# A change to a kernel

A Trainium2 kernel in raw Bass. Each change is traced through the code before it is run; then its result is given, and at the end why.

## The inputs

From the reference program:

~~~python
D_MODEL = 1024
BATCH = 1
SEQ = 256
DEPTH = 2
DEC_BATCH = 8
DEC_SEQ = 16
PAST_LEN = 128
CHUNK = 64
Q_BLOCK = 128
N_EVEN = (DEPTH + 1) // 2
N_ODD = DEPTH // 2
FOX_HEADS = 8
FOX_HD = 64
RET_HEADS = 4
RET_DK = 64
RET_DV = 128
ROPE_BASE = 10000.0
CONV_W = 31
CONV_CH = D_MODEL
N_GROUPS = 4
EXP_PER_GROUP = 8
TOP_K = 2
D_EXPERT = 256
EPS = 1e-6
FOX_W = FOX_HEADS * FOX_HD
RET_QK_W = RET_HEADS * RET_DK
RET_V_W = RET_HEADS * RET_DV
MIX_IN = 3 * FOX_W + FOX_HEADS + 2 * RET_QK_W + 2 * RET_V_W
MIX_OUT = FOX_W + RET_V_W
kernel_name = "hybrid_stream_encoder_step"
F32 = jnp.float32
_drawn_inputs = setup_inputs
def setup_inputs(seed: int = 0) -> dict:
    key = jax.random.key(seed)
    ks = list(jax.random.split(key, 32))
    def nrm(i, shape, scale):
        return scale * jax.random.normal(ks[i], shape, F32)
    return {
        'x_prompt': nrm(0, (BATCH, SEQ, D_MODEL), 1.0),
        'x_sample': nrm(1, (DEC_BATCH, DEC_SEQ, D_MODEL), 1.0),
        'cache_fox_k': nrm(2, (N_EVEN, DEC_BATCH, PAST_LEN, FOX_HEADS, FOX_HD), 1.0),
        'cache_fox_v': nrm(3, (N_EVEN, DEC_BATCH, PAST_LEN, FOX_HEADS, FOX_HD), 1.0),
        'cache_fox_logf': jax.nn.log_sigmoid(2.0 + nrm(4, (N_EVEN, DEC_BATCH, PAST_LEN, FOX_HEADS), 1.0)),
        'state_ret': nrm(5, (N_EVEN, DEC_BATCH, RET_HEADS, RET_DK, RET_DV), 0.5),
        'cache_conv': nrm(6, (N_ODD, DEC_BATCH, CONV_W - 1, CONV_CH), 0.5),
        'norm_mix': 1.0 + nrm(7, (DEPTH, D_MODEL), 0.02),
        'norm_ffn': 1.0 + nrm(8, (DEPTH, D_MODEL), 0.02),
        'w_in_mix': nrm(9, (N_EVEN, D_MODEL, MIX_IN), D_MODEL ** -0.5),
        'b_forget': 2.0 + nrm(10, (N_EVEN, FOX_HEADS), 0.5),
        'fox_q_gain': 1.0 + nrm(11, (N_EVEN, FOX_HD), 0.02),
        'fox_k_gain': 1.0 + nrm(12, (N_EVEN, FOX_HD), 0.02),
        'ret_gn_gain': 1.0 + nrm(13, (N_EVEN, RET_V_W), 0.02),
        'w_out_mix': nrm(14, (N_EVEN, MIX_OUT, D_MODEL), MIX_OUT ** -0.5),
        'w_pw1': nrm(15, (N_ODD, D_MODEL, 2 * CONV_CH), D_MODEL ** -0.5),
        'b_pw1': nrm(16, (N_ODD, 2 * CONV_CH), 0.02),
        'w_dw': nrm(17, (N_ODD, CONV_W, CONV_CH), CONV_W ** -0.5),
        'b_dw': nrm(18, (N_ODD, CONV_CH), 0.02),
        'conv_ln_g': 1.0 + nrm(19, (N_ODD, CONV_CH), 0.02),
        'conv_ln_b': nrm(20, (N_ODD, CONV_CH), 0.02),
        'w_pw2': nrm(21, (N_ODD, CONV_CH, D_MODEL), CONV_CH ** -0.5),
        'w_router_group': nrm(22, (DEPTH, D_MODEL, N_GROUPS), D_MODEL ** -0.5),
        'b_router_group': nrm(23, (DEPTH, N_GROUPS), 0.01),
        'w_router_expert': nrm(24, (DEPTH, D_MODEL, N_GROUPS * EXP_PER_GROUP), D_MODEL ** -0.5),
        'b_router_expert': nrm(25, (DEPTH, N_GROUPS * EXP_PER_GROUP), 0.01),
        'w_exp_gate': nrm(26, (DEPTH, N_GROUPS, EXP_PER_GROUP, D_MODEL, D_EXPERT), D_MODEL ** -0.5),
        'w_exp_up': nrm(27, (DEPTH, N_GROUPS, EXP_PER_GROUP, D_MODEL, D_EXPERT), D_MODEL ** -0.5),
        'w_exp_down': nrm(28, (DEPTH, N_GROUPS, EXP_PER_GROUP, D_EXPERT, D_MODEL), D_EXPERT ** -0.5),
    }
def setup_inputs(seed=0):
    import zlib
    import numpy as np
    out = dict(_drawn_inputs(seed))
    spreads = {}
    factors = {'fox_q_gain': 3.047, 'fox_k_gain': 3.114, 'conv_ln_b': 4.158}
    for name, (base, spread) in spreads.items():
        noise = np.random.default_rng([zlib.crc32(name.encode()), seed]).standard_normal(out[name].shape)
        drawn = base * np.exp(spread * noise) if base else spread * noise
        out[name] = __import__('jax').numpy.asarray(drawn.astype(out[name].dtype))
    for name, factor in factors.items():
        out[name] = (out[name] * factor).astype(out[name].dtype)
    return out
~~~

## The kernel

This version passes the check below. Parts that the changes do not touch are left out, as marked.

~~~python
import itertools
from contextlib import ExitStack
import numpy as np
import concourse.bass as bass
from concourse import mybir
F32 = mybir.dt.float32
F32R = mybir.dt.float32r
I32 = mybir.dt.int32
ALU = mybir.AluOpType
ACT = mybir.ActivationFunctionType
AXX = mybir.AxisListType.X
P = 128
D = 1024
KD = D // P
NT = 3
TOK = NT * P
SEQ, NS, LS, PAST = 256, 8, 16, 128
FH, FD = 8, 64
RH, RK, RV = 4, 64, 128
MIX = 3 * FH * FD + 2 * RH * RK + 2 * RH * RV
QO, KO, VO = 0, FH * FD, 2 * FH * FD
FF_COL = 3 * FH * FD
RQO = 3 * FH * FD
RVO = RQO + 2 * RH * RK
RGO = RVO + RH * RV
CONV_W, HIST = 31, 30
NG, EPG, NE, FE = 4, 8, 32, 256
# ... lines 28 to 34 stand in the diff
NEG = -1e30
NBLK = TOK // LS
PBLK = SEQ // LS
STRIP = 32
NSTRIP = P // STRIP
ROUNDS = 3
PE_TAPS = ROUNDS * NSTRIP
UNIT = 2048
LO, HI, SLOTS = 6, 12, 16
RINGS = ((12, 13, 14, 15, 0, 1, 6, 7, 8, 9, 10, 11, 2, 3, 4, 5), (6, 7, 8, 9, 10, 11, 0, 1, 12, 13, 14, 15, 2, 3, 4, 5))
LOADS = 6 * NE // 2
LAPS = LOADS // SLOTS
UNITS = NE // 2 + 2
EMPTY = 1024
UCOL = 256
def gammas():
    return 1.0 - 2.0 ** (-5.0 - np.arange(RH, dtype=np.float64))
def layout(parts):
    at, n = {}, 0
    for name, width in parts:
        at[name] = (n, n + width)
        n += width
    return at, n
CONSTS, CONST_W = layout([
    ("ident", P), ("tri", P), ("strict", P), ("ones", P), ("blk", P), ("mask", 2 * P), ("smask", TOK), ("suffix", P), ("cos", NT * 32), ("sin", NT * 32), ("iota", CAP), ("tie", EPG),
    ("onesd", P), ("eps", 1), ("strip", STRIP), ("tid", NT)])
RCONSTS, RCONST_W = layout([
    ("dec_p", RH * P), ("dec_s", RH * P), ("kdec_p", RH), ("kdec_s", 2 * RH), ("qdec_p", RH * P),
    ("qdec_s", RH * P)])
SMALL, SMALL_W = layout([("gains", 4 * KD), ("wr", 2 * KD * NR), ("br", 2 * NR), ("smt", 40), ("wdt", KD * CONV_W), ("gq", 1)])
MIXC, MIXC_W = layout([("clf", NS * FH), ("wf", KD * STRIP), ("gk", FD), ("bf", FH)])
ORDER = (6, 7, 8, 9, 0, 1, 2, 3, 4, 5, 10, 11)
ITEMS = 2 * FH
N_IN = MIX // UCOL
N_A = N_IN + 2 + 4
RING = (7, 6, 0, 1)
RET_BANK = (7, 6, 6, 6, 7, 6)
def constants():
    p = np.arange(P)
    c = np.zeros((P, CONST_W), np.float64)
    def put(name, a):
        a0, a1 = CONSTS[name]
        c[:, a0:a1] = np.asarray(a, np.float64).reshape(P, a1 - a0)
    k, m = p[:, None], p[None, :]
    put("ident", k == m)
    put("tri", k <= m)
    put("strict", k < m)
    put("ones", np.ones((P, P)))
    put("blk", (k <= m) & (k // LS == m // LS))
    put("mask", np.concatenate([np.zeros((P, P)), np.where(m <= k, 0.0, NEG)], 1))
    par = (p // LS) % 2
    new = (m <= k) & (k // LS == m // LS)
    put("smask", np.where(np.concatenate([np.broadcast_to(par[:, None] == q, (P, P)) for q in (0, 1)] + [new], 1), 0.0, NEG))
    put("suffix", k > m)
    pos = np.stack([p, P + p, PAST + p % LS], 1).astype(np.float32)
    freq = (np.float32(10000.0) ** (-np.arange(32, dtype=np.float32) / np.float32(32))).astype(np.float32)
# ... lines 91 to 97 stand in the diff
    put("tid", np.stack([p + P * t - EMPTY for t in range(NT)], 1))
    put("strip", (p % STRIP)[:, None] == np.arange(STRIP)[None, :])
    g = gammas()
    r = np.zeros((P, RCONST_W), np.float64)
    def putr(name, a):
        a0, a1 = RCONSTS[name]
        r[:, a0:a1] = np.asarray(a, np.float64).reshape(P, a1 - a0)
    diff = np.maximum(m - k, 0)
    idx = p % LS
    putr("dec_p", np.stack([np.where(k <= m, gg ** diff, 0.0) for gg in g], 1))
    putr("dec_s", np.stack([np.where((k <= m) & (k // LS == m // LS), gg ** diff, 0.0) for gg in g], 1))
    putr("kdec_p", np.stack([gg ** (P - 1.0 - p) for gg in g], 1))
    putr("kdec_s", np.stack([np.where(par == q, gg ** (LS - 1.0 - idx), 0.0) for gg in g for q in (0, 1)], 1))
    putr("qdec_p", np.broadcast_to(np.stack([gg ** (p + 1.0) for gg in g], 0)[None], (P, RH, P)))
    half = (p // RK)[:, None, None]
    putr("qdec_s", np.where(par[None, None, :] == half, np.stack([gg ** (idx + 1.0) for gg in g], 0)[None], 0.0))
    return c.astype(np.float32), r.astype(np.float32)
class InOrder:
    def __init__(self, eng, own):
        self.eng, self.own, self.count, self.open = eng, own, {}, {}
    def do(self, ins, sem=None):
        sem = self.own if sem is None else sem
        n = self.count.get(id(sem), 0) + 1
        self.count[id(sem)] = n
        self.open[id(sem)] = (sem, n)
        ins.then_inc(sem, 1)
    def settle(self):
        for sem, n in self.open.values():
            self.eng.wait_ge(sem, n)
        self.open = {}
    def link(self, ins, sem=None):
        self.do(ins, sem)
# ... lines 130 to 135 left out
def build(nc, a, o):
    with ExitStack() as ctx:
        sems = {}
        def S(name):
            if name not in sems:
                sems[name] = ctx.enter_context(nc.semaphore(name))
            return sems[name]
# ... lines 143 to 163 left out
        NW = keep("steps", [P, 8], I32)
# ... lines 165 to 170 left out
        C = {n: cst[:, x0:x1] for n, (x0, x1) in CONSTS.items()}
# ... lines 172 to 221 left out
        G = rm("G", [P, 2, NT * 2, CAP])
# ... lines 223 to 240 left out
        R8 = rm("R8", [P, 48])
        HT2 = rm("hid_by_token", [P, 2, FE])
        HID = rm("HID", [P, 2, 2, 2, CAP])
        SV = rm("SV", [P, NP, NT * 2])
        IDX = rm("IDX", [P, NP, 2], I32)
        SC = rm("SC", [P, NP, 2])
# ... lines 247 to 266 left out
        PS = nc.alloc_psum_tensor("PS", [P, 8, 512], F32)
# ... lines 268 to 270 left out
        def past(eng, name, n):
            if not isinstance(n, int) or n > 0:
                eng.wait_ge(S(name), n)
        def layer_base(lay, extra):
            return (extra * NP + NP, extra + 1) if lay else (0, 0)
        def unit_of(p):
            return p + 2 if p >= 2 else p
# ... lines 278 to 281 left out
        def _(sp):
            for i in range(2):
                sp.dma_start(HT[:, 4 * i:4 * i + 4, :], a["x_feat"][:, 4 * i:4 * i + 4, :]).then_inc(S(f"xf_in{i}"), 16)
            def unit(seg, i):
                return slot[i % LO][:, :], S(f"full{i % LO}")
            for i in range(N_A):
                dst, full = unit("a", i)
# ... lines 289 to 305 left out
            def freed(b, q):
                past(sp, "gu_done" if q % 6 < 4 else "d_done", b + (q // 6 + 1))
            def expert_loads(lay, extra0):
# ... lines 309 to 312 left out
                sp.wait_ge(S("steps_known"), lay + 1)
                n = sp.value_load(NW[0:1, lay:lay + 1], min_val=0, max_val=MAXWIN - 1)
                with sp.Fori(1, n * 2 + 2) as half:
                    for q in range(LOADS // 2):
                        freed(b + half * (NP // 2), q - SLOTS)
# ... lines 318 to 333 left out
            for i in range(12):
                if i < 2:
                    sp.wait_ge(S("gu_done"), b1 - 1)
                elif i < LO:
                    sp.wait_ge(S("gu_done" if i < 4 else "d_done"), b1)
                else:
                    sp.wait_ge(S("glu_done"), 2 * ((i - LO) // 2) + 2)
                dst, full = unit("c", i)
# ... lines 342 to 364 left out
        def _(pool):
            pool.dma_start(small[:, :], a["small"]).then_inc(S("small_in"), 16)
            pool.wait_ge(S("x_in"), 16)
            pool.dma_start(rcst[:, :], a["rcst"]).then_inc(S("ret_in"), 16)
            pool.dma_start(STt[:, :, :, :], a["state"]).then_inc(S("state_in"), 16)
            pool.dma_start(GN[:, :], a["gn"]).then_inc(S("gn_in"), 16)
            def store(dst, src, sem="stored"):
                pool.dma_start(dst, src).then_inc(S(sem), 16)
            tiles = "b (t p) h d -> p (b t) (h d)"
            flat = "b l h d -> (b l) (h d)"
            pool.wait_ge(S("lf_ready"), 1)
            store(o["fox_logf_prompt"][0].rearrange("b (t p) h -> p (b t) h", p=P), LF[:, 0:2, :], "mix_stored")
            store(o["fox_logf_sample"][0].rearrange("b l h -> (b l) h"), LF[:, 2, :], "mix_stored")
            pool.wait_ge(S("kd_ready"), 1)
            pool.wait_ge(S("ret_tr"), NT)
            nc.gpsimd.memset(QT[FD:FD + 1, :, :], 1.0).then_inc(S("ones_ready"), 1)
            pool.wait_ge(S("s2_ready"), RH)
            store(o["state_prompt"], S1[0:RK, :, 1, :])
            pool.wait_ge(S("stn_ready"), 4)
            store(o["state_sample"], STN[:, :, :, :])
            pool.wait_ge(S("csum_read"), 1)
            pool.wait_ge(S("rs_done"), RH)
            pool.wait_ge(S("qd_ready"), 1)
            pool.dma_start(KT[FD:FD + 1, :, :], CR[0:FH, :]).then_inc(S("kt_row"), 16)
            pool.wait_ge(S("y_done"), RH)
            pool.wait_ge(S("stored"), 16 * STATE_STORES)
            pool.dma_start(KTC[0:FD, :, :, :], a["k_past"]).then_inc(S("kc_in"), 16)
            pool.dma_start(KTC[FD:FD + 1, :, :, :].rearrange("o b h n -> o (b h) n"),
                           CT[0:NS * FH, :]).then_inc(S("kc_in"), 16)
            pool.wait_ge(S("k_ready"), NT)
            store(o["fox_k_prompt"][0].rearrange(tiles, p=P), PJ[:, 0:2, KO:VO], "mix_stored")
            store(o["fox_k_sample"][0].rearrange(flat), PJ[:, 2, KO:VO], "mix_stored")
            pool.wait_ge(S("pj_ready"), 30)
# ... lines 398 to 413 stand in the diff
                for t in range(NT):
                    pool.wait_ge(S("x_mixed"), 2 * NT * lay + 2 * t + 2)
                    pool.dma_start(rows[lay][P * t:P * (t + 1), :], X[:, t, :]).then_inc(S("rows_in"), 16)
                pool.wait_ge(S("rows_in"), 16 * NT * (lay + 1))
                b0, u0 = layer_base(lay, extra0)
                gather(lay, b0, u0, 0)
                gather(lay, b0, u0, 1)
                pool.wait_ge(S("steps_known"), lay + 1)
                n = pool.value_load(NW[0:1, lay:lay + 1], min_val=0, max_val=MAXWIN - 1)
                with pool.Fori(0, n + 1) as w:
                    b, u = b0 + w * NP, u0 + w
                    for p in range(NP):
                        if p + 2 < NP:
                            gather(lay, b, u, p + 2)
                        if p >= 1:
                            scatter(lay, b, p - 1)
                    scatter(lay, b, NP - 1)
                    gather(lay, b + NP, u + 1, 0)
                    gather(lay, b + NP, u + 1, 1)
                return n
            extra0 = moe(0, 0)
            pool.wait_ge(S("uhist_ready"), KD)
            store(o["conv_prompt"], U[:, :, PBLK - 1, LS:LS + HIST])
            pool.wait_ge(S("unew_ready"), KD)
            store(o["conv_new"], UN[:, :, :])
            moe(1, extra0)
            pool.wait_ge(S("stored"), 16 * (STATE_STORES + CONV_STORES))
            pool.wait_ge(S("mix_stored"), 16 * 7)
        @block.tensor
        def _(pe):
# ... lines 444 to 485 left out
            def ret_scores(h):
# ... lines 487 to 494 left out
                for t in range(NT):
                    tt = slice(P * t, P * (t + 1))
# ... lines 497 to 541 left out
            for h in range(RH):
                for j in range(4):
                    rows = slice(32 * j, 32 * j + 32)
# ... lines 545 to 672 left out
            def out_half(seg, first, lhs, lay, t, h, parts=None):
# ... lines 674 to 683 left out
                for u in range(2 * h, 2 * h + 2):
                    if t == 0 and lay:
                        full(seg, first + u)
                    w = dense(first + u)
# ... lines 688 to 751 left out
                if lay == 0:
                    pe.wait_ge(S("wr_ready"), 2)
                    pe.wait_ge(S("mf_ready"), NT)
                logits(0)
                half(2, 0)
                token_transposes(1)
                half(2, 1)
                logits(1)
                token_transposes(2)
                logits(2)
            project_out(0, fox_projected)
            def moe(lay, extra0):
                pe.wait_ge(S("chosen"), lay + 1)
                mm(PS[:, 0, 0:NT * NE], C["strict"], SE[:, :, :].rearrange("p t e -> p (t e)"), start=True, stop=False,
                   skip_group_check=True)
                mm(PS[:, 0, NE:3 * NE], C["ones"], bc(SE[:, 0, :], 1, 2), start=False, stop=False, skip_group_check=True)
                mm(PS[:, 0, 2 * NE:3 * NE], C["ones"], SE[:, 1, :], start=False, stop=True, skip_group_check=True
                   ).then_inc(S("ranks_done"), 1)
                for t in range(NT):
                    last = mm(PS[:, 5, 0:NE], C["ones"], SE[:, t, :], start=t == 0, stop=t == NT - 1)
                last.then_inc(S("counts_done"), 1)
                def looked_up(b, u, p, unit, cols):
                    n = len(range(4)[cols])
                    pe.wait_ge(S("g_ready"), b + (3 * lay + p + 1))
                    if unit == 2:
                        pe.wait_ge(S("gates_ready"), lay + 1)
                    past(pe, "idx_read", u * UNITS + (4 * lay + (unit - 1 if unit >= 2 else 0)))
                    for t in range(NT):
                        for e in range(2):
                            last = mm(PS[CAP * e:CAP * (e + 1), 6 + unit % 2, 0:n], G[:, p % 2, 2 * t + e, :],
# ... lines 782 to 788 stand in the diff
                                                   ident)
                        if k % 4 == 3:
                            last.then_inc(S("rows_tr"), 1)
# ... lines 792 to 798 stand in the diff
                            full_pair(u, 6 * p + k // 2)
                        for e in range(2):
                            w = slot[RINGS[lay][(6 * p + 2 * (k // 4) + e) % SLOTS]]
                            last = mm(PS[CAP * e:CAP * (e + 1), 2 + p % 2, :], XG[:, p % 2, k, CAP * e:CAP * (e + 1)],
                                      w[:, 2 * FE * (k % 4):2 * FE * (k % 4 + 1)], start=k == 0, stop=k == KD - 1,
                                      skip_group_check=True)
                    last.then_inc(S("gu_done"), 1)
                def hidden_transposed(b, p):
                    pe.wait_ge(S("hid_ready"), b + (p + 1))
                    for j in range(2):
                        last = nc.tensor.transpose(PS[:, 2 + p % 2, P * j:P * (j + 1)], HT2[:, p % 2, P * j:P * (j + 1)],
                                                   ident)
# ... lines 811 to 817 stand in the diff
                            for e in range(2):
                                w = slot[RINGS[lay][(6 * p + 4 + e) % SLOTS]][:, :].rearrange("p (j n) -> p j n", j=2)
                                last = mm(PS[CAP * e:CAP * (e + 1), 4 + n, :], HID[:, p % 2, j, e, :],
                                          w[:, j, 512 * n:512 * (n + 1)], start=j == 0, stop=j == 1,
                                          skip_group_check=True)
                    last.then_inc(S("d_done"), 1)
                def first_looked_up(b, u):
                    for p in range(2):
                        looked_up(b, u, p, p, slice(1, 3))
                    for p in range(2):
                        looked_up(b, u, p, p + 2, slice(0, 4, 3))
                b0, u0 = layer_base(lay, extra0)
                first_looked_up(b0, u0)
                pe.wait_ge(S("steps_known"), lay + 1)
                n = pe.value_load(NW[0:1, lay:lay + 1], min_val=0, max_val=MAXWIN - 1)
                with pe.Fori(0, n + 1) as w:
                    b, u = b0 + w * NP, u0 + w
                    rows_transposed(b, u, 0)
                    for p in range(NP):
                        gate_up(b, u, p)
                        if p + 1 < NP:
                            rows_transposed(b, u, p + 1)
                        if p + 2 < NP:
                            looked_up(b, u, p + 2, p + 4, slice(0, 4))
                        if p >= 1:
                            down(b, u, p - 1)
                        hidden_transposed(b, p)
                    down(b, u, NP - 1)
                    first_looked_up(b + NP, u + 1)
                for p in range(2):
                    pe.wait_ge(S(f"gathered{p}"), (u0 + n) * (8 * NP) + (8 * NP + 16 * (lay + 1)))
                return n
            extra0 = moe(0, 0)
            def x_transposes(ts, ks):
                for k in ks:
                    for t in ts:
                        last = nc.tensor.transpose(PS[:, k, P * t:P * (t + 1)], X[:, t, P * k:P * (k + 1)], ident)
                    if 2 in ts:
# ... lines 856 to 880 left out
            def taps(c):
# ... lines 882 to 885 left out
                for m in range(ROUNDS):
                    for i in range(NSTRIP):
                        rows = slice(STRIP * i, STRIP * (i + 1))
# ... lines 889 to 924 left out
        def _(act):
# ... lines 926 to 1044 left out
                    q.do(A(PJ[:, :, RGO:MIX], PJ[:, :, RGO:MIX], ACT.Silu), S("rg_silu"))
                    preload(ACT.Exp)
                if i in (8, 9):
                    for t in (range(2) if i == 8 else (2,)):
                        act.wait_ge(S("mr_tr"), t + 1)
                        q.do(A(HT[:, 4:8, P * t:P * (t + 1)], PS[:, 6 + t % 2, :].rearrange("p (k n) -> p k n", n=P),
                               ACT.Copy), S("mr_ready"))
                if i in (11, 12):
                    fox_mixed(i - 11)
            preload(ACT.Sqrt)
            def moe(lay, extra0):
                if lay:
                    preload(ACT.Sqrt)
                else:
                    fox_mixed(2)
                act.wait_ge(S("stored"), 16 * (STATE_STORES + lay * CONV_STORES))
                gain = 2 * lay + 1
                for t in range(NT):
                    act.wait_ge(S("x_mixed"), 2 * NT * lay + 2 * t + 2)
                    square(gain, t, XSQ[:, :])
                    rms(gain, t, t + 1)
                    act.wait_ge(S("xt_done"), 2 * NT * lay + 2 * t + 1)
                    q.do(A(HM[:, 0:4, P * t:P * (t + 1)], PS[:, 4, :].rearrange("p (k n) -> p k n", n=P), ACT.Copy),
                         S("hm_act"))
                preload(ACT.Exp)
                act.wait_ge(S("gl_centred"), lay + 1)
                q.link(A(E4[:, :, :], E4[:, :, :], ACT.Exp), S("gl_exp"))
                act.wait_ge(S("d_ready"), lay + 1)
                q.link(A(R8[:, 21:24], R8[:, 18:21], ACT.Exp), S("d_exp"))
                preload(ACT.Silu)
# ... lines 1075 to 1081 stand in the diff
                    A(HID[:, p % 2, :, :, :].rearrange("p j e n -> p (j e n)"), PS[:, 2 + p % 2, 0:FE], ACT.Copy
                      ).then_inc(S("hidT_ready"), 1)
# ... lines 1084 to 1090 stand in the diff
                act.wait_ge(S("steps_known"), lay + 1)
                n = act.value_load(NW[0:1, lay:lay + 1], min_val=0, max_val=MAXWIN - 1)
                with act.Fori(0, n + 1) as w:
                    b, u = b0 + w * NP, u0 + w
                    for p in range(NP):
                        silu(b, u, p)
                        if p >= 1:
# ... lines 1098 to 1104 stand in the diff
            extra0 = moe(0, 0)
            preload(ACT.Sqrt)
            for t in range(NT):
                act.wait_ge(S("x_done"), t + 1)
                square(2, t, SQC[:, t, :])
            rms(2, 0, NT)
            act.wait_ge(S("rb_done"), 1)
            q.do(A(RB[:, :].rearrange("p (t n) -> p t n", t=NT), PS[:, 0:NT, TOK:TOK + P], ACT.Copy), S("rb_ready"))
            act.wait_ge(S("hist_in"), 16)
            q.do(A(U[:, :, PBLK:, 0:HIST], HS[:, :, :, :], ACT.Copy))
            q.settle()
            def sigmoids(c):
                act.wait_ge(S("glu_done"), c + 1)
                if c >= 2:
                    act.wait_ge(S("u_ready"), c - 1)
                q.do(A(SGC[:, c % 2, :], PS[:, 2 * (c % 2) + 1, 0:TOK], ACT.Sigmoid, bias=SMT[:, 8 + c:9 + c]),
                     S("sig_ready"))
            sigmoids(0)
            for c in range(KD):
                act.wait_ge(S("u_ready"), c + 1)
                q.do(A(U[:, c, 1:PBLK, HIST - LS:HIST], U[:, c, 0:PBLK - 1, HIST:], ACT.Copy))
                q.do(A(U[:, c, 2:PBLK, 0:HIST - LS], U[:, c, 0:PBLK - 2, 2 * LS:], ACT.Copy))
                q.settle()
                q.link(A(stat[:, 12:13], C["eps"], ACT.Copy), S("uhist_ready"))
                q.do(A(UN[:, c, :].rearrange("p (b l) -> p b l", b=NS), U[:, c, PBLK:, HIST:], ACT.Copy),
                     S("unew_ready"))
                if c + 1 < KD:
                    sigmoids(c + 1)
                act.wait_ge(S("taps_done"), c + 1)
                if c >= 2:
# ... lines 1135 to 1156 left out
        def _(dve):
            q = InOrder(dve, S("dve_step"))
            V = nc.vector
            def tt(out, in0, in1, op, sem=None):
                q.link(V.tensor_tensor(out, in0, in1, op), sem)
            def ts(out, in0, s1, s2, op0, op1=None, sem=None):
                if op1 is None:
                    q.link(V.tensor_scalar(out, in0, s1, None, op0), sem)
                else:
                    q.link(V.tensor_scalar(out, in0, s1, s2, op0, op1), sem)
            def red(out, in_, op, sem=None, negate=None):
                q.link(V.tensor_reduce(out=out, in_=in_, axis=AXX, op=op, negate=negate), sem)
# ... lines 1169 to 1178 left out
            ts(GQ[0:FD, :], GQ[0:FD, :], FD ** -0.5, None, ALU.mult, sem=S("gq_ready"))
            dve.wait_ge(S("mix_in"), 16)
            dve.wait_ge(S("ff_in"), 1)
            tt(FF[:, :, :], FF[:, :, :], bc(BF[:, :], 1, NT), ALU.add)
            lt, ff = (v[:, :, :].rearrange("p t h -> p (t h)") for v in (LT, FF))
            q.link(V.scalar_tensor_tensor(lt, ff, -1.0, ff, ALU.mult, ALU.max), S("ff_abs"))
            ts(FF[:, :, :], FF[:, :, :], 0.0, None, ALU.min)
# ... lines 1186 to 1188 left out
            def rotate(t):
# ... lines 1190 to 1197 left out
                q.link(V.tensor_tensor(RT[:, t, :, RK // 2:RK], T1[:, t], T2[:, t], ALU.add))
                ts(RT[:, t, RH:2 * RH, :], RT[:, t, RH:2 * RH, :], RK ** -0.5, None, ALU.mult, sem=S("rot_ready"))
# ... lines 1200 to 1218 left out
            def decay(h):
# ... lines 1220 to 1229 left out
                q.link(V.scalar_tensor_tensor(S1[0:RK, h, 1, :], S1[0:RK, h, 0, :], float(gam[h] ** P),
                                              PS[0:RK, 2 + h % 2, P:2 * P], ALU.mult, ALU.add), S("s2_ready"))
            def centre(h):
                dve.wait_ge(S("yr_ready"), NT * (h + 1))
                mean = stat[:, 0:12].rearrange("p (t h) -> p t h", h=RH)[:, :, h]
                ts(mean, mean, 1.0 / RV, None, ALU.mult)
# ... lines 1236 to 1244 left out
            for j in range(4):
                for h in range(RH):
                    q.do(V.scalar_tensor_tensor(STN[:, j, h, :], STt[:, j, h, :], float(gam[h] ** LS),
                                                PS[:, j, RV * h:RV * (h + 1)], ALU.mult, ALU.add),
# ... lines 1249 to 1254 left out
            def head_norms(c0, i):
                for t in range(NT):
# ... lines 1257 to 1259 left out
                    red(MS[:, FH * t:FH * (t + 1)], sq.rearrange("p (h d) -> p h d", d=FD), ALU.add,
# ... lines 1261 to 1279 left out
            def mask(i):
# ... lines 1281 to 1284 left out
                if i < FH:
                    q.do(V.scalar_tensor_tensor(SS[:, i % 2, 0:P], PS[:, i % 2, 0:P], CQ[:, 0, h:h + 1],
                                                C["mask"][:, P:2 * P], ALU.add, ALU.add))
                    q.link(V.scalar_tensor_tensor(SS[:, i % 2, P:3 * P], PS[:, i % 2, P:3 * P], CQ[:, 1, h:h + 1],
                                                  C["mask"], ALU.add, ALU.add))
# ... lines 1290 to 1292 left out
                else:
                    q.link(V.scalar_tensor_tensor(SS[:, i % 2, :], PS[:, i % 2, 0:TOK], CQ[:, 2, h:h + 1], C["smask"],
                                                  ALU.add, ALU.add))
# ... lines 1296 to 1310 left out
            def add_ret(n):
# ... lines 1312 to 1314 left out
                q.link(V.tensor_tensor(v, v, PS[:, RET_BANK[n], :], ALU.add), S("r_added"))
            def add_half(lay, i):
# ... lines 1317 to 1319 left out
                q.do(V.tensor_tensor(v, v, PS[:, RING[i % 4], :], ALU.add), S("x_mixed"))
# ... lines 1321 to 1338 left out
            def tile_tail(lay, t):
# ... lines 1340 to 1345 left out
                q.do(V.scalar_tensor_tensor(LG[:, t, :], PS[:, 2 + t % 2, 0:NR], norms[:, gain, 6 + t:7 + t],
                                            BR[:, lay, :], ALU.mult, ALU.add), S("lg_ready"))
# ... lines 1348 to 1356 left out
            def first_max(onehot, best, rank_):
                red(best, SE[:, :, :], ALU.max)
# ... lines 1359 to 1363 left out
                red(rank_, onehot[:, :, :], ALU.max)
                tt(onehot[:, :, :], onehot[:, :, :], bc(rank_, 2, NE), ALU.is_equal)
            def moe(lay, extra0):
                gl = LG[:, :, 0:NG]
                red(R8[:, 0:3], gl, ALU.max)
                for t in range(NT):
                    q.do(V.scalar_tensor_tensor(OH[:, t, :], LG[:, t, 0:NG], R8[:, t:t + 1], C["tie"][:, 0:NG],
                                                ALU.is_equal, ALU.mult))
                q.settle()
                red(R8[:, 3:6], OH[:, :, :], ALU.max)
                for t in range(NT):
                    q.do(V.tensor_scalar(FAR[:, t, :], OH[:, t, :], R8[:, 3 + t:4 + t], -NEG, ALU.is_equal, ALU.mult))
                q.settle()
                for t in range(NT):
                    q.do(V.scalar_tensor_tensor(SE[:, t, :].rearrange("p (g e) -> p g e", g=NG),
                                                bc(FAR[:, t, :], 2, EPG), NEG,
                                                LG[:, t, NG:NR].rearrange("p (g e) -> p g e", g=NG), ALU.add, ALU.add))
                q.settle()
                first_max(O1, R8[:, 12:15], R8[:, 3:6])
                q.link(V.scalar_tensor_tensor(SE[:, :, :], O1[:, :, :], 2 * NEG, SE[:, :, :], ALU.mult, ALU.add))
                first_max(O2, R8[:, 15:18], R8[:, 3:6])
                tt(SE[:, :, :], O1[:, :, :], O2[:, :, :], ALU.add, S("chosen"))
                tt(E4[:, :, :], gl, bc(R8[:, 0:3], 2, NG), ALU.subtract, S("gl_centred"))
                tt(R8[:, 18:21], R8[:, 15:18], R8[:, 12:15], ALU.subtract, S("d_ready"))
                gain = 2 * lay + 1
                q.do(V.tensor_copy(TB[:, :, :, 1], bc(C["tid"], 2, NE)))
                q.do(V.tensor_copy(TB[:, :, :, 2], bc(norms[:, gain, 6:9], 2, NE)))
                q.do(V.scalar_tensor_tensor(TB[:, :, :, 0], O2[:, :, :], float(TOK), bc(C["tid"], 2, NE), ALU.mult, ALU.add))
                q.settle()
                dve.wait_ge(S("ranks_done"), lay + 1)
                q.link(V.scalar_tensor_tensor(SL[:, :, :], PS[:, 0, 0:NT * NE].rearrange("p (t n) -> p t n", t=NT), 1.0,
                                              SE[:, :, :], ALU.add, ALU.mult))
                sl = SL[:, :, :].rearrange("p t (q e) -> p q t e", e=2)
                q.link(V.tensor_scalar(SV[:, :, :].rearrange("p q (t e) -> p q t e", e=2), sl, -1.0, None, ALU.add))
                def onehot(u, p):
                    past(dve, "idx_done", u * UNITS + (4 * lay + (p + 1 if p >= 2 else 0)))
                    V.tensor_tensor(G[:, p % 2, :, :], bc(C["iota"], 1, NT * 2), bc(SV[:, p, :], 2, CAP),
                                    ALU.is_equal).then_inc(S("g_ready"), 1)
                def index_out(u, p, unit, cols):
                    dve.wait_ge(S("idx_done"), u * UNITS + (4 * lay + unit + 1))
                    n = len(range(2)[cols])
                    q.do(V.tensor_scalar(IDX[:, p, {slice(0, 1): slice(1, 2), slice(1, 2): slice(0, 1)}.get(cols, cols)],
                                         PS[:, 6 + unit % 2, 0:n], float(EMPTY), None, ALU.add))
# ... lines 1407 to 1417 stand in the diff
                                        bc(GC[:, gain, 4 * h:4 * h + 4], 2, P), ALU.mult).then_inc(S("xg_ready"), 1)
                def gates():
                    dve.wait_ge(S("gl_exp"), lay + 1)
                    red(R8[:, 6:9], E4[:, :, :], ALU.add)
                    q.link(V.reciprocal(R8[:, 9:12], R8[:, 6:9]))
                    dve.wait_ge(S("d_exp"), lay + 1)
                    ts(R8[:, 24:27], R8[:, 21:24], 1.0, None, ALU.add)
                    q.link(V.reciprocal(R8[:, 24:27], R8[:, 24:27]))
                    tt(R8[:, 27:30], R8[:, 24:27], R8[:, 9:12], ALU.mult)
                    tt(R8[:, 30:33], R8[:, 27:30], R8[:, 21:24], ALU.mult)
                    tt(O1[:, :, :], O1[:, :, :], bc(R8[:, 27:30], 2, NE), ALU.mult)
                    tt(O2[:, :, :], O2[:, :, :], bc(R8[:, 30:33], 2, NE), ALU.mult)
                    tt(TB[:, :, :, 3], O1[:, :, :], O2[:, :, :], ALU.add, S("gates_ready"))
# ... lines 1431 to 1440 stand in the diff
                def first_gates(u):
                    index_out(u, 0, 2, slice(1, 2))
                    index_out(u, 1, 3, slice(1, 2))
                    onehot(u, 2)
                b0, u0 = layer_base(lay, extra0)
                onehot(u0, 0)
                onehot(u0, 1)
                first_indices(u0)
                extra_windows()
                gates()
                first_gates(u0)
                n = dve.value_load(NW[0:1, lay:lay + 1], min_val=0, max_val=MAXWIN - 1)
                with dve.Fori(0, n + 1) as w:
                    b, u = b0 + w * NP, u0 + w
                    rows_out(b, 0)
                    for p in range(NP):
                        hidden(b, p)
                        if p + 1 < NP:
                            rows_out(b, p + 1)
                        if p + 2 < NP:
# ... lines 1461 to 1467 stand in the diff
                    first_indices(u + 1)
                    first_gates(u + 1)
                for t in range(NT):
                    dve.wait_ge(S(f"outs_in{t}"), 16 * (lay + 1))
                    for c in range(2):
                        tt(X[:, t, :], X[:, t, :], YB[t][:, c, :], ALU.add, S("x_done") if c else None)
                return n
            extra0 = moe(0, 0)
            rstd(2, 0, NT, NT + 2)
            for t in range(NT):
                q.do(V.tensor_scalar(DN[:, t, :], ident, norms[:, 2, 6 + t:7 + t], None, ALU.mult),
                     S("dn_ready") if t == NT - 1 else None)
            q.do(V.memset(U[:, :, 0, 0:HIST], 0.0))
            q.link(V.memset(U[:, :, 1, 0:HIST - LS], 0.0))
            dve.wait_ge(S("rb_ready"), 1)
            for k in range(KD):
                dve.wait_ge(S("tr_done"), k + 1)
                q.do(V.scalar_tensor_tensor(HC[:, k, :], PS[:, k, 0:TOK], GC[:, 2, k:k + 1], RB[:, :], ALU.mult,
                                            ALU.mult), S("hc_ready"))
            def blocks(x):
                return x.rearrange("p (b l) -> p b l", l=LS)
            def gated(c):
                dve.wait_ge(S("sig_ready"), c + 1)
                q.do(V.scalar_tensor_tensor(U[:, c, :, HIST:], blocks(PS[:, 2 * (c % 2), 0:TOK]), SMT[:, c:c + 1],
                                            blocks(SGC[:, c % 2, :]), ALU.add, ALU.mult), S("u_ready"))
            def diagonals(c):
                if c >= 2:
                    dve.wait_ge(S("taps_done"), c - 1)
                q.do(V.tensor_tensor(DG[:, c % 2, :, :], bc(C["strip"], 1, PE_TAPS),
# ... lines 1497 to 1499 left out
            for c in range(KD):
# ... lines 1501 to 1505 left out
                for w in range(PE_TAPS, CONV_W):
# ... lines 1507 to 1513 left out
                    if n == 0:
                        ins = V.tensor_scalar(acc, src, tap, SMT[:, 16 + c:17 + c], ALU.mult, ALU.add)
                    elif n == 1:
                        ins = V.tensor_scalar(acc, src, tap, None, ALU.mult)
                    else:
                        ins = V.scalar_tensor_tensor(acc, src, tap, acc, ALU.mult, ALU.add)
                    q.do(ins, side)
                q.settle()
                q.link(V.tensor_tensor(YC[:, c, :], YC[:, c, :], YD[:, :], ALU.add), S("conv_sum"))
                dve.wait_ge(S("fold_out"), c + 1)
                q.do(V.tensor_tensor(YC[:, c, :], YC[:, c, :], FO[:, c % 2, :], ALU.add), S("y_conv"))
# ... lines 1525 to 1546 left out
def spread(x):
    return np.broadcast_to(x.reshape(1, -1), (P, x.size))
def arrange(x):
# ... lines 1550 to 1554 left out
    cols = np.concatenate([x["b_pw1"][0], x["b_dw"][0], x["conv_ln_g"][0], x["conv_ln_b"][0]], 0).reshape(40, P).T
    small = [by_feature(gains).transpose(2, 0, 1), router.reshape(2, KD, P, NR).transpose(2, 0, 1, 3), spread(bias), cols,
# ... lines 1557 to 1595 left out
~~~

## The check

Each version is built for the chip and then run in the instruction-level simulator with its race detector on. The run must end, and the outputs must be finite and agree with the reference within bounds. A version can fail by a data race, a semaphore race, a deadlock, NaN or inf, wrong values, a read of memory that it has not written, or a refusal by the build. The simulator fills memory that was never written with NaN and refuses most reads of bytes that still belong to an earlier tile.

## Change 1, to the kernel above

~~~diff
--- before.py
+++ after.py
@@ -28,7 +28,7 @@
 NR = NG + NE
 CAP = 64
 NP = NE // 2
-MAXWIN = TOK // CAP
+MAXWIN = 12
 EPS = 1e-6
 STATE_STORES = 2
 CONV_STORES = 2
@@ -91,7 +91,7 @@
     ang = (pos[:, :, None] * freq[None, None, :]).astype(np.float32).astype(np.float64)
     put("cos", np.cos(ang))
     put("sin", np.sin(ang))
-    put("iota", np.broadcast_to(np.arange(CAP), (P, CAP)))
+    put("iota", np.broadcast_to(np.where(np.arange(CAP) < 32, np.arange(CAP), 1e6), (P, CAP)))
     put("tie", np.broadcast_to(EPG - np.arange(EPG), (P, EPG)))
     put("onesd", np.full((P, P), 1.0 / D))
     put("eps", np.full((P, 1), EPS))
@@ -398,16 +398,18 @@
             store(o["fox_v_prompt"][0].rearrange(tiles, p=P), PJ[:, 0:2, VO:RQO], "mix_stored")
             store(o["fox_v_sample"][0].rearrange(flat), PJ[:, 2, VO:RQO], "mix_stored")
             store(o["conv_kept"], a["cache_conv"][0, :, LS:HIST, :], "mix_stored")
-            def reached(first, m, second, n):
-                past(pool, first, m)
-                past(pool, second, n)
+            def reached(name, n):
+                pool.wait_ge(S(name), n)
                 pool.sem_inc(S("pool_step"), 1)
             def gather(lay, b, u, p):
-                reached("idx_read", u * UNITS + (4 * lay + unit_of(p) + 1), "rows_tr", b * 2 + (2 * (p - 1) if p >= 2 else 0))
+                past(pool, "rows_tr", b * 2 + (2 * (p - 1) if p >= 2 else 0))
+                reached("idx_read", u * UNITS + (4 * lay + unit_of(p) + 1))
                 pool.indirect_dma_start(XGT[:, p % 2, :], None, rows[lay], bass.IndirectOffsetOnAxis(IDX[:, p, 1:2], 0),
                                         bounds_check=TOK - 1, oob_is_err=False).then_inc(S(f"gathered{p % 2}"), 16)
             def scatter(lay, b, p):
-                reached("y_ready", b + (p + 1), "scattered", b * 16 + 16 * p)
+                if p:
+                    pool.wait_ge(S("scattered"), b * 16 + 16 * p)
+                reached("y_ready", b + (p + 1))
                 pool.indirect_dma_start(outs[lay], bass.IndirectOffsetOnAxis(IDX[:, p, 0:1], 0), Y[:, p % 2, :], None,
                                         bounds_check=2 * TOK - 1, oob_is_err=False).then_inc(S("scattered"), 16)
             def moe(lay, extra0):
@@ -782,7 +784,8 @@
                                       TB[:, t, 2 * p + e, cols], start=t == 0, stop=t == NT - 1, skip_group_check=True)
                     last.then_inc(S("idx_done"), 1)
                 def rows_transposed(b, u, p):
-                    past(pe, "xg_ready", b * 2 + 2 * p)
+                    if p:
+                        pe.wait_ge(S("xg_ready"), b * 2 + 2 * p)
                     pe.wait_ge(S(f"gathered{p % 2}"), u * (8 * NP) + 16 * (lay + p // 2 + 1))
                     for k in range(KD):
                         last = nc.tensor.transpose(PS[:, k // 4, P * (k % 4):P * (k % 4 + 1)], XGT[:, p % 2, P * k:P * (k + 1)],
@@ -792,7 +795,8 @@
                 def full_pair(u, q):
                     pe.wait_ge(S(f"ex_full{q % SLOTS // 2}"), u * (32 * LAPS) + (32 * (q // SLOTS) + 32))
                 def gate_up(b, u, p):
-                    past(pe, "hidT_ready", b + (p - 1 if p >= 2 else 0))
+                    if p >= 2:
+                        pe.wait_ge(S("hidT_ready"), b + (p - 1))
                     for k in range(KD):
                         if k % 4 == 0:
                             pe.wait_ge(S("xg_ready"), b * 2 + (2 * p + k // 4 + 1))
@@ -811,7 +815,8 @@
                     last.then_inc(S("hid_tr"), 1)
                 def down(b, u, p):
                     pe.wait_ge(S("hidT_ready"), b + (p + 1))
-                    past(pe, "y_ready", b + p)
+                    if p:
+                        pe.wait_ge(S("y_ready"), b + p)
                     full_pair(u, 6 * p + 4)
                     for n in range(2):
                         for j in range(2):
@@ -1075,7 +1080,8 @@
                 def silu(b, u, p):
                     act.wait_ge(S("gu_done"), b + (p + 1))
                     act.wait_ge(S("idx_read"), u * UNITS + (4 * lay + unit_of(p) + 1))
-                    past(act, "hid_ready", b + p)
+                    if p:
+                        act.wait_ge(S("hid_ready"), b + p)
                     A(SG[:, :], PS[:, 2 + p % 2, 0:FE], ACT.Silu, scale=SC[:, p, 0:1]).then_inc(S("silu_ready"), 1)
                 def hidden_out(b, p):
                     act.wait_ge(S("hid_tr"), b + (p + 1))
@@ -1084,7 +1090,8 @@
                 def y_out(b, u, p):
                     act.wait_ge(S("d_done"), b + (p + 1))
                     act.wait_ge(S("idx_read"), u * UNITS + (4 * lay + p + 3))
-                    past(act, "scattered", b * 16 + 16 * (p - 1) if p >= 2 else b * 16)
+                    if p >= 2:
+                        act.wait_ge(S("scattered"), b * 16 + 16 * (p - 1))
                     A(Y[:, p % 2, :], PS[:, 4:6, :].rearrange("p a n -> p (a n)"), ACT.Copy,
                       scale=SC[:, p, 1:2]).then_inc(S("y_ready"), 1)
                 b0, u0 = layer_base(lay, extra0)
@@ -1098,7 +1105,7 @@
                             y_out(b, u, p - 1)
                         hidden_out(b, p)
                     y_out(b, u, NP - 1)
-                act.wait_ge(S("scattered"), (b0 + n * NP) * 16 + 16 * NP)
+                    act.wait_ge(S("scattered"), b * 16 + 16 * NP)
                 for t in range(NT):
                     act.dma_start(YB[t], outs[lay].rearrange("(c t p) n -> t p c n", c=2, p=P)[t]).then_inc(S(f"outs_in{t}"), 16)
                 return n
@@ -1407,11 +1414,13 @@
                     q.do(V.tensor_copy(SC[:, p, cols], PS[:, 6 + unit % 2, n:2 * n]), S("idx_read"))
                 def hidden(b, p):
                     dve.wait_ge(S("silu_ready"), b + (p + 1))
-                    past(dve, "hid_tr", b + (p - 1 if p >= 2 else 0))
+                    if p >= 2:
+                        dve.wait_ge(S("hid_tr"), b + (p - 1))
                     V.scalar_tensor_tensor(HT2[:, p % 2, :], PS[:, 2 + p % 2, FE:2 * FE], SC[:, p, 0:1], SG[:, :],
                                            ALU.mult, ALU.mult).then_inc(S("hid_ready"), 1)
                 def rows_out(b, p):
-                    past(dve, "gu_done", b + (p - 1 if p >= 2 else 0))
+                    if p >= 2:
+                        dve.wait_ge(S("gu_done"), b + (p - 1))
                     for h in range(2):
                         dve.wait_ge(S("rows_tr"), b * 2 + (2 * p + h + 1))
                         V.tensor_tensor(XG[:, p % 2, 4 * h:4 * h + 4, :], PS[:, h, :].rearrange("p (k n) -> p k n", n=P),
@@ -1431,10 +1440,10 @@
                 def extra_windows():
                     dve.wait_ge(S("counts_done"), lay + 1)
                     q.link(V.tensor_reduce(out=R8[:, 33:34], in_=PS[:, 5, 0:NE], axis=AXX, op=ALU.max))
-                    ts(R8[:, 34:39], C["iota"][:, 1:MAXWIN], float(CAP), None, ALU.mult)
-                    ts(R8[:, 34:39], R8[:, 34:39], R8[:, 33:34], None, ALU.is_lt)
-                    red(R8[:, 39:40], R8[:, 34:39], ALU.add)
-                    ts(NW[:, lay:lay + 1], R8[:, 39:40], 1.0, None, ALU.mult, sem=S("steps_known"))
+                    ts(R8[:, 34:45], C["iota"][:, 1:MAXWIN], 32.0, None, ALU.mult)
+                    ts(R8[:, 34:45], R8[:, 34:45], R8[:, 33:34], None, ALU.is_lt)
+                    red(R8[:, 45:46], R8[:, 34:45], ALU.add)
+                    ts(NW[:, lay:lay + 1], R8[:, 45:46], 1.0, None, ALU.mult, sem=S("steps_known"))
                 def first_indices(u):
                     index_out(u, 0, 0, slice(0, 1))
                     index_out(u, 1, 1, slice(0, 1))
@@ -1461,7 +1470,7 @@
                             index_out(u, p + 2, p + 4, slice(0, 2))
                         if p + 3 < NP:
                             onehot(u, p + 3)
-                    V.tensor_scalar(SV[:, :, :], SV[:, :, :], float(-CAP), None, ALU.add).then_inc(S("sv_moved"), 1)
+                    V.tensor_scalar(SV[:, :, :], SV[:, :, :], -32.0, None, ALU.add).then_inc(S("sv_moved"), 1)
                     dve.wait_ge(S("sv_moved"), u + 1)
                     onehot(u + 1, 0)
                     onehot(u + 1, 1)
~~~

### Trace

1. Hunks in order.
   - `MAXWIN` goes from 6 to 12.
   - "iota" keeps 0..31 and holds 1e6 in columns 32..63.
   - `reached` takes one name. `gather` waits on `rows_tr`, then on `idx_read`. `scatter` waits on `scattered` only for p≥1.
   - PE: the `xg_ready` wait stays only for p≥1 (banks 0-1), `hidT_ready` in `gate_up` only for p≥2 (banks 2-3), and `y_ready` in `down` only for p≥1 (banks 4-5).
   - ACT: `hid_ready` only for p≥1 (SG), and `scattered` in `y_out` only for p≥2 (Y). The final `scattered` wait moves inside the loop.
   - DVE: `hid_tr` (HT2) and `gu_done` (XG) only for p≥2. `extra_windows` uses R8[34:45] and column 45. SV moves by -32.

2. Does the window count still cover every token? The test is 32k < max count for k = 1..11, from `C["iota"][:, 1:MAXWIN]`, whose values 1..11 lie below the 1e6 region. A count of 40 gives n=1, so two windows cover ranks 0..63. A count of 384 gives n=11 (352 < 384), and 12 windows cover 384. `max_val=MAXWIN - 1` is 11. The slices have 11 columns, and R8 has 48 columns, so 45 fits. The count closes.

3. Does each rank match exactly one slot? SV starts as rank, or -1 for an expert not chosen. In window w it is rank-32w, and iota matches only 0..31. Rank 35 gives 35 (no match; slot 35 holds 1e6), then 3 (a match). Entries at -1 fall to -33. No rank is handled twice.

4. What do slots 32..63 carry? G is zero there, so IDX is 0+1024. The gather bound is 383 and the scatter bound 767, both with `oob_is_err=False`, so these rows are skipped. SC is 0, so Y is zero times finite data and is not stored. XGT rows in these slots are never gathered. The code before the change had the same need for slots above an expert's count: 384*2/32 is 24 tokens on average against 64 slots. No printed hunk changes this.

5. Counters across windows. A window has 18 units (0..17), 16 one-hots with 3 more per layer, 8 gathers per parity (128 = 8*NP), 16 scatters (256), and 96 loads in two halves, `Fori(1, n*2+2)`. For n=1 SP runs halves 1, 2, 3 after the first one. In half 1, q=0 gives `freed(b+8, -16)`, that is b+8-3+1 = b+6, which equals load 32 // 6 + 1 = 6. Layer 1 starts at u=extra+1. The last trip's prefetch is counted by `4 * lay`, `3 * lay` and `16 * (lay + ...)`.

6. PE `rows_transposed(b', 0)` without its `xg_ready` wait writes banks 0-1. PE's own `gate_up(b, 15)` waited for `b*2 + 32`, so DVE's last read of these banks is over. `gate_up(b', 0)` and `(b', 1)` write banks 2 and 3. `down(b, 15)` waited `hidT_ready` ≥ b+16, which covers both hidden_out reads; silu and hidden reads precede those through `hid_ready` and `hid_tr`. Both close.

7. PE `down(b', 0)` without its `y_ready` wait is the sharp one: may it write banks 4-5 while `y_out(b, 15)` reads them? PE's own down chain already stops this: its `hidT_ready` wait needs ACT's `hidden_out(b', 0)`, issued after `y_out(b, 15)`. Besides, `rows_transposed(b', 0)` waits `gathered0` ≥ (u+1)*128+16(lay+1), and Pool issues that gather after `scatter(lay, b, NP - 1)`, before which Pool itself waited `y_ready` ≥ b+16. So y_out(15), y_ready, Pool's wait, the gather, gathered0 and PE's wait form a chain, and the bank is free. Between layers PE waits for all `gathered` counts after the loop, and these carry the same chain.

8. ACT `silu(b', 0)` overwrites SG, read by `hidden(b, 15)`. ACT's `hidden_out(b, 15)` waited `hid_tr` ≥ b+16, which PE raises after `hid_ready` b+16. Closed. `y_out(b', 0)` and `(b', 1)` overwrite Y slots 0 and 1, read by scatters 14 and 15. The moved wait, `b * 16 + 16 * NP`, stands at the end of every trip, so both have landed. In the last trip it also precedes the `outs` loads, with b = b0+16n.

9. Can the moved wait deadlock? Scatter 15 needs `scattered` b*16+240 and `y_ready` b+16. ACT has issued y_out 15 by then, and Pool's earlier gathers need only `rows_tr` and `idx_read`. Pool's gathers for the next window come after scatter 15. No cycle.

10. Pool `scatter(b', 0)` no longer waits on `scattered`. It waits `y_ready` b'+1, which comes from ACT's y_out(b', 0), issued after ACT saw `scattered` b'*16. Increments from two windows therefore cannot overlap on this semaphore, which matters because the Trainium skill on DMA says a shared count in flight can be met by a later DMA's early engine increments. For gathers, `rows_tr` still holds b*2 for p<2, so each parity has one gather in flight. Swapping two waits before one DMA changes nothing.

11. DVE `hidden(b', 0)` and `(b', 1)` overwrite HT2. `silu_ready` b'+1 comes from ACT after its wait on `hid_tr` b+16, which covers the transposes of 14 and 15. `rows_out(b', 0)` and `(b', 1)` overwrite XG. DVE's `hidden(b, 15)` waited `silu_ready` b+16, and silu 15 waited `gu_done` b+16. Both close.

12. IDX reuse, now that a second window is likely. `first_gates(u+1)` writes IDX[:,0:2,0:1], read by scatters 0 and 1. DVE passed silu 15, issued after y_out(13), which waited `b*16+192`: twelve scatters done. IDX[:,2] is written after `hidden(b', 0)`, behind ACT's full `scattered` wait. Gather columns were consumed before `rows_tr`. `sv_moved` reaches u+1 once per window, and the next onehot waits for it.

13. The riskiest new access is `down(b', 0)` into banks 4-5, closed by Pool's `y_ready` wait ahead of the next gather. All removed waits have a transitive cover, and the arithmetic covers every rank. What remains is left-out initialisation and any builder limit. The forecast is that the check is met.

Verdict before the run: it passes the check (chance of passing: 88 in 100).

### Result

The version failed with a data race.

~~~text
RaceCondition: Single-core race (core 0)
READ(X_49) without proper synchronization with prior op WRITE(X_49) which is DVE instruction #486, but this READ is only synchronized with DVE instructions through #480.
Prior Instruction I-8401 : DVE TensorTensor wait:S[outs_in0]>=16 out=[dt.float32@X_49_set:[[3072, 128], [1, 1024]]] in=[dt.float32@X_49_set:[[3072, 128], [1, 1024]], dt.float32@slot12_67_set:[[2048, 128], [1, 1024]]] op=AluOpType.add  update:S[dve_step]++1
Current Instruction I-8404 : DVE TensorTensor wait:S[idx_read]>=22 out=[dt.float32@X_49_set:[[3072, 128], [1, 1024]]] in=[dt.float32@X_49_set:[[3072, 128], [1, 1024]], dt.float32@slot12_67_set+1024:[[2048, 128], [1, 1024]]] op=AluOpType.add  update:S[x_done]++1
~~~

## Trying a fix

Both instructions named are adds of DVE into `X[:, 0, :]` after the window loop: I-8401, behind `outs_in0`, adds half 0 and raises `dve_step`; I-8404 adds half 1 and raises `x_done`. `InOrder` counts in Python, once per traced line. The loop body calls `index_out` 14 + 2 + 2 = 18 times, and each call raises `dve_step` through `q.do`. With n extra windows the semaphore runs 18n ahead of the count, so the settling wait likely made in left-out `link` passes before I-8401 ends. The printed `idx_read` >= 22 is the same static count, 4 + 18. The 32-rank windows made n positive and exposed this. A repair can keep `dve_step` out of the loop. No printed wait needs it for `IDX`: `gather` waits for `idx_read`, raised by the following `SC` copy. That count may lag harmlessly.

~~~diff
--- before.py
+++ after.py
@@ -1410,6 +1410,6 @@
                     dve.wait_ge(S("idx_done"), u * UNITS + (4 * lay + unit + 1))
                     n = len(range(2)[cols])
-                    q.do(V.tensor_scalar(IDX[:, p, {slice(0, 1): slice(1, 2), slice(1, 2): slice(0, 1)}.get(cols, cols)],
-                                         PS[:, 6 + unit % 2, 0:n], float(EMPTY), None, ALU.add))
+                    V.tensor_scalar(IDX[:, p, {slice(0, 1): slice(1, 2), slice(1, 2): slice(0, 1)}.get(cols, cols)],
+                                    PS[:, 6 + unit % 2, 0:n], float(EMPTY), None, ALU.add)
                     q.do(V.tensor_copy(SC[:, p, cols], PS[:, 6 + unit % 2, n:2 * n]), S("idx_read"))
                 def hidden(b, p):
~~~

With no `dve_step` increment left in the loop, Python and the semaphore agree for any n, so I-8404 waits for I-8401, and layer 1 and the convolution settle correctly too. The `IDX` write now carries no increment, but the next instruction on the same engine raises `idx_read`, on which its readers already relied. The remaining risk is a further fault in the second layer or after it, which the first run never reached. Chance of passing: 82 in 100.

The patched version passed the check.

The run passed and supports exact `dve_step` targets after the loop. The patched version was not run on a chip. It cures the fault and gives up no part of the change. `idx_read` still goes through `q.do` on every trip, so its recorded targets stay 18 low for each extra window run so far. That is harmless here, because the printed readers of `IDX` and `SC` wait with targets that carry `u`, or behind such a wait. That `link` settles is inferred, since its remaining lines are left out; the `idx_read` >= 22 on I-8404 and the pass agree with it. Moving that increment out of `q` as well would be tidier.

## Why change 1 failed

The rule that decides the case is that a read must be ordered after an earlier write on the same engine. Where a recorded target is the only thing that orders the pair, it must not be met before the write's own increment, and a count that has fallen behind the real one no longer ensures that. Before the change a second window needed an expert count above 64, so n was likely 0 and both counts agreed.

The Trainium skill on VectorE says DRAIN does not make a same-engine read-after-write safe, with a `[P,1]` statistic used as the next scalar operand measured stale. In the failing version, layer 1's `R8[:, t:t + 1]` after `red` loses its wait the same way when layer 0 has n≥1, so on a chip that read could be stale (not run). For the reported pair alone, a full-width rereading, harm is less clear (not run).

The trace in hindsight. No step visited `InOrder`. Step 5 ("Counters across windows") counted only semaphores whose targets carry `b` or `u`, and step 12 took up `index_out`'s writes without its `q.do`. The unstated assumption was that every wait scales with the trip count. The printed line `n = self.count.get(id(sem), 0) + 1` shows otherwise, and in the failing version the printed `q.settle()` after layer 1's `OH` writes would use a `dve_step` target 18n too low.

Step 2 worked out that a count of 40 gives n=1, so the condition was in hand. Step 13's claim that only initialisation and builder limits remained was therefore false. The removed waits traced in steps 6 to 11 did not produce this failure, and the patched version keeps those removals. The arithmetic of steps 2, 3 and 5 recounts correctly.

To carry over. When a change makes a runtime loop take more than one trip, list every increment in its body that a build-time counter records, and compare real with recorded values at each later wait that uses such a count, in the loop and after it. Where one engine's compute instructions alone raise the semaphore, as with `dve_step` here, a wait whose target has fallen behind is a fault only where nothing else orders the pair.
